# A change to a kernel

A Trainium2 kernel in raw Bass. Each change is traced through the code before it is run; then its result is given, and at the end why.

## The inputs

From the reference program:

~~~python
D_MODEL = 2048
BATCH = 1
SEQ = 256
DEPTH = 1
PLE_DIM = 256
CHUNK = 128
SGU_GROUPS = 8
SGU_GROUP_DIM = 128
SGU_WIDTH = SGU_GROUPS * SGU_GROUP_DIM
SB_HEADS = 8
SB_HEAD_DIM = 128
SB_WIDTH = SB_HEADS * SB_HEAD_DIM
Q_BLOCK = 128
FFN_HIDDEN = ((8 * D_MODEL + 3 * 256 - 1) // (3 * 256)) * 256
EPS = 1e-6
IN_COLS = 2 * SGU_WIDTH + 3 * SB_WIDTH + 2 * D_MODEL
N_MEM = 256
D_MIX = D_MODEL
D_CONV = 3 * D_MIX // 8
D_POOL = 3 * D_MIX // 8
D_XATT = D_MIX // 4
CONV_HEAD_DIM = 128
CONV_HEADS = D_CONV // CONV_HEAD_DIM
CONV_WIDTH = 3
POOL_WINDOWS = (2, 4, 8, 16)
POOL_GROUPS = len(POOL_WINDOWS)
POOL_GROUP_DIM = D_POOL // POOL_GROUPS
XATT_HEADS = 4
XATT_HEAD_DIM = D_XATT // XATT_HEADS
D_FF = ((8 * D_MODEL // 3 + 255) // 256) * 256
FFN_CONV_WIDTH = 3
D_IN = 3 * D_CONV + D_POOL + D_XATT
_drawn_inputs = setup_inputs
def setup_inputs(seed=0):
    out = dict(first_inputs(seed))
    for name, value in second_inputs(seed + 1).items():
        if name != "x":
            out[name + "_2"] = value
    return out
def setup_inputs(seed=0):
    import zlib
    import numpy as np
    out = dict(_drawn_inputs(seed))
    spreads = {}
    factors = {'sgu_norm_g': 4.246,
     'q_norm_g': 6.023,
     'k_norm_g': 6.213,
     'ple_norm_g': 6.022,
     'g_mem_2': 8.0,
     'pool_scale_2': 8.798,
     'ffn_conv_b_2': 26.861,
     'g_ffn_2': 5.13}
    for name, (base, spread) in spreads.items():
        noise = np.random.default_rng([zlib.crc32(name.encode()), seed]).standard_normal(out[name].shape)
        drawn = base * np.exp(spread * noise) if base else spread * noise
        out[name] = __import__('jax').numpy.asarray(drawn.astype(out[name].dtype))
    for name, factor in factors.items():
        out[name] = (out[name] * factor).astype(out[name].dtype)
    return out
~~~

## The kernel

This version passes the check below. Parts that the changes do not touch are left out, as marked.

~~~python
from contextlib import ExitStack
import numpy as np
import concourse.bass as bass
from concourse import mybir
P = 128
T = 256
D = 2048
FF = 5632
KF = FF // P
EPS = 1e-6
RAW = 4
RING = 4
WARM = 16
G = 1024
ALU = mybir.AluOpType
ACT = mybir.ActivationFunctionType
F32 = mybir.dt.float32
FR = mybir.dt.float32r
AX_X = mybir.AxisListType.X
GAINS = (
    ("attn", 16), ("gq", 1), ("gk", 1), ("sgu", 8), ("ffn", 16), ("ple", 16), ("mix", 16), ("mem", 16),
    ("ffn2", 16), ("conv", 18), ("pscale", 6), ("fconv", 264), ("fbias", 88),
    ("inv", 6), ("m4", 6), ("m8", 6), ("m16", 6), ("inv16", 96),
)
COL = {}
for _name, _n in GAINS:
# ... lines 27 to 33 stand in the diff
        self.n = 0
        self.ops = []
        self.waited = {}
    def wait(self, tokens):
        for token in tokens:
            if token is None:
                continue
            if isinstance(token, list):
                self.wait(token)
                continue
            sem, value = token
            if self.waited.get(sem.name, 0) < value:
                self.waited[sem.name] = value
                self.ops.append(lambda e, s=sem, v=value: e.wait_ge(s, v))
    def do(self, fn, *tokens):
        self.wait(tokens)
        self.n += 1
        self.ops.append(lambda e: fn(e).then_inc(self.sem, 1))
        return (self.sem, self.n)
    def plain(self, fn, *tokens):
        self.wait(tokens)
        self.ops.append(fn)
# ... lines 56 to 58 left out
class Loads:
# ... lines 60 to 62 left out
    def load(self, sem, dst, src, *tokens):
        self.count[sem.name] = self.count.get(sem.name, 0) + 16
        self.queue.plain(lambda e: e.dma_start(dst, src).then_inc(sem, 16), *tokens)
        return (sem, self.count[sem.name])
# ... lines 67 to 71 left out
class Chunk:
    def __init__(self, kind, after):
        self.kind = kind
        self.after = after
        self.drained = []
        self.last = None
        self.done = None
def two_block_kernel(nc, t, out):
    with ExitStack() as ctx:
# ... lines 81 to 91 left out
        o_wh = reserve(RING * 4096)
        o_wl = reserve(RING * 4096)
# ... lines 94 to 106 left out
        wh = view("wh", [P, RING, G], o_wh, FR)
        wl = view("wl", [P, RING, G], o_wl, FR)
        X = view("X", [P, 2, D], o_x)
# ... lines 110 to 117 left out
        Y = view("Y", [P, 1024], o_y)
        Z = view("Z", [P, 1024], o_z)
        YF = Y.rearrange("p (c t) -> p c t", c=4)
        YQ = Y.rearrange("p (q g c j) -> p q g c j", q=4, g=2, c=4)
        ZT = Z.rearrange("p (g c j) -> p c g j", g=8, c=4)
        ZA = Z.rearrange("p (g a e) -> p g a e", g=2, a=4)
        TA = tmp[:, 0:1024]
        ST = TA.rearrange("p (b c) -> p b c", b=2)
# ... lines 126 to 151 left out
        K = 1024
# ... lines 153 to 183 left out
        rows2 = view("rows2", [P, 2, 512], o_b + 84 * K)
# ... lines 185 to 192 left out
        act = Queue(sem("s_act"))
        dve = Queue(sem("s_dve"))
        gp = Queue(sem("s_gp"))
        loads = Loads(sp)
# ... lines 197 to 200 left out
        def at(step, fn):
            todo.setdefault(step, []).append(fn)
        def gemm_chunk(src, kind, operand, order, after=None, index=0, bank=None, between=()):
            chunk = Chunk(kind, after)
            if bank is None:
                chunk.before = chunks[-2] if len(chunks) > 1 else None
                chunk.bank = 2 * (len(chunks) % 2)
                chunks.append(chunk)
# ... lines 209 to 211 left out
            for i, k0 in enumerate(order):
                for fn in (f for j, f in between if j == i):
                    fn()
                granules.append((chunk, src[index, i], operand, k0, i == 0, i == len(order) - 1))
            chunk.last = len(granules) - 1
            if after is not None:
                at(chunk.last + RING, lambda s=chunk.last + RING: after(s, chunk))
# ... lines 219 to 224 left out
        def fold(sq, first, *tokens):
            k = dve.do(lambda e: e.tensor_tensor(sq[:, 0:512], sq[:, 0:512], sq[:, 512:1024], ALU.add), *tokens)
# ... lines 227 to 236 left out
        def norm_end(step, norm):
# ... lines 238 to 245 left out
            at(step, root)
            at(step + 1, invert)
        def squares(n, tok, norm):
            for b in range(2):
                norm["sq"] = act.do(lambda e, b=b: e.activation(TB[:, 512 * b:512 * b + 512],
                                                                X[:, b, 512 * n:512 * n + 512], ACT.Square,
# ... lines 252 to 260 left out
        def inverse(r, v, w, *tokens):
            return newton(r, v, w, dve.do(lambda e: e.reciprocal(r, r), *tokens))
        def newton(r, v, w, *tokens):
            k = dve.do(lambda e: e.scalar_tensor_tensor(w, r, -0.5, r, ALU.mult, ALU.mult), *tokens)
            k = dve.do(lambda e: e.tensor_tensor(w, w, v, ALU.mult), k)
            return dve.do(lambda e: e.scalar_tensor_tensor(r, w, 1.5, r, ALU.add, ALU.mult), k)
        def spread(step, j, src, src_tok, gname, dest, free, norm, gap=4):
            got = {}
            def first():
                got["hi"] = []
                for c in range(4 * j, 4 * j + 4):
                    got["hi"].append(act.do(lambda e, c=c: e.activation(dest.hi[:, c, :], src[:, c, :], ACT.Copy,
                                                                        scale=gain(gname, c)), src_tok(), free()))
                got["sq"] = act.do(lambda e: e.activation(TB, src[:, 4 * j:4 * j + 4, :].rearrange("p k t -> p (k t)"),
                                                          ACT.Square), part_tok.get("tb"))
            def second():
                for i, c in enumerate(range(4 * j, 4 * j + 4)):
                    dest.ready[c] = dve.do(lambda e, c=c: e.scalar_tensor_tensor(
                        dest.lo[:, c, :], src[:, c, :], gain(gname, c), dest.hi[:, c, :].bitcast(F32),
                        ALU.mult, ALU.subtract), got["hi"][i])
                got["part"] = part_tok["tb"] = fold(TB, j == 0, got["sq"])
            def third():
                norm_sum(got["part"], norm)
            at(step, first)
            at(step + 1, second)
            if j == 3:
                at(step + gap, third)
                norm_end(step + gap, norm)
        part_tok = {}
        def stage_rows(chunk, dst, scale, *tokens):
            tok = [act.do(lambda e, b=b: e.activation(dst[:, b, :], banks(chunk)[b], ACT.Copy, scale=scale[:, b:b + 1]),
                          chunk.done, *tokens) for b in range(2)]
# ... lines 293 to 312 stand in the diff
        def unfold(s, n, tok, gname, dest, free, norm):
# ... lines 314 to 320 stand in the diff
                    hi = act.do(lambda e, c=c, i=i: e.activation(tiles(dest.hi[:, c:c + 1, :]), ZT[:, i:i + 1],
                                                                 ACT.Copy, scale=gain(gname, c)), g["t"], free())
                    dest.ready[c] = dve.do(lambda e, c=c, i=i: e.scalar_tensor_tensor(
                        tiles(dest.lo[:, c:c + 1, :]), ZT[:, i:i + 1], gain(gname, c),
# ... lines 325 to 331 stand in the diff
        def residual(gname, dest, norm, free, n):
            def after(s, chunk):
                tok = [dve.do(lambda e, b=b: e.tensor_tensor(
                    X[:, b, 512 * n:512 * n + 512], banks(chunk)[b], X[:, b, 512 * n:512 * n + 512], ALU.add),
                    chunk.done, got_mats["x"]) for b in range(2)]
                chunk.drained = list(tok)
                unfold(s, n, tok, gname, dest, free, norm)
            return after
        st_tok = {}
        norm1 = {"rt": RT}
        norm2 = {"rt": RT}
        norm3 = {"rt": RT}
        norm4 = {"rt": RT}
        normm = {"rt": RTM}
        norm5 = {"rt": RT}
        norm6 = {"rt": RT}
        LSET = "natural_log_exp_and_others"
        act.plain(lambda e: e.preload_act_table_set("gelu_apprx_tanh_and_others"))
# ... lines 350 to 354 left out
        t_attn = loads.load(s_attn, cst[:, 0:16], t["cst"][:, 0:16])
        t_x = []
        def load_x(j):
            t_x.append(loads.load(s_in[j], XT[:, 2 * j:2 * j + 2, :], t["xt"][:, 2 * j:2 * j + 2, :]))
# ... lines 359 to 396 left out
        def after_vsgu(n):
            def after(s, chunk):
# ... lines 399 to 402 left out
                def z():
                    for b in range(2):
                        tok.append(act.do(lambda e, b=b: e.activation(VS[:, b, sl], banks(chunk)[b],
                                                                      ACT.Gelu_apprx_tanh, scale=RT[:, b:b + 1]),
                                          chunk.done, norm1["tok"]))
                    chunk.drained = list(tok)
# ... lines 409 to 422 left out
                    for b in range(2):
                        v = VS[:, b, sl].rearrange("p (g c) -> p g c", c=P)
                        vs_tok[n] = dve.do(lambda e, b=b, v=v: e.tensor_tensor(
                            v, v, ss[:, 4 * b:4 * b + 4].unsqueeze(2).broadcast_to([P, 4, P]), ALU.mult), g["r"], tok)
                at(s + 1, a)
                at(s + 2, b)
                at(s + 3, c)
                at(s + 4, d)
            return after
        vs_tok = {}
        u_tok = {}
        def after_u(n):
            def after(s, chunk):
                rows = rows1[n]
                g = {}
                def a():
                    g["u"] = [act.do(lambda e, b=b: e.activation(rows[:, b, :], banks(chunk)[b], ACT.Gelu_apprx_tanh,
                                                                 scale=RT[:, b:b + 1]), chunk.done, norm1["tok"])
# ... lines 441 to 453 stand in the diff
            loads.load(s_misc, WS[:], t["ws"])
            loads.load(s_misc, tri[:], t["tri"])
            got_mats["ident"] = loads.load(s_ident, ident[:], t["ident"])
            got_mats["ws"] = loads.load(s_misc, BS[:], t["bs"].partition_broadcast(P))
        def mask_ws():
            got_mats["wsm"] = dve.do(lambda e: e.tensor_tensor(WS[:], WS[:], tri[:].unsqueeze(1).broadcast_to([P, 8, P]),
                                                               ALU.mult), got_mats["ws"])
        at(20, mask_ws)
        bank_free = {4: None, 5: None, 6: None, 7: None}
        def sgu_pair(step, q):
            bk = 6 + q % 2
            g = {}
            def a():
                for i in range(2):
                    for b in range(2):
                        gg = 2 * q + i
                        g["mm"] = pe.do(lambda e, i=i, b=b, gg=gg: e.matmul(
                            ps[:, bk, i * T + b * P:i * T + b * P + P], VS[:, b, gg * P:(gg + 1) * P], WS[:, gg, :],
                            start=True, stop=True), vs_tok[q // 2], got_mats["wsm"], bank_free[bk])
            def b():
                g["y"] = []
                for i in range(2):
# ... lines 476 to 481 left out
                    g["y"].append(dve.do(lambda e, i=i, gg=gg: e.tensor_tensor(U[:, gg, :], U[:, gg, :],
# ... lines 483 to 490 left out
            at(step, a)
            at(step + 1, b)
            at(step + 2, c)
            at(step + 3, d)
        def after_qk(dst, g_ap, n):
            def after(s, chunk):
                rows = rows1[n]
                g = {}
                def a():
                    g["sq"] = [act.do(lambda e, b=b: e.activation(TB[:, 512 * b:512 * b + 512], banks(chunk)[b],
                                                                  ACT.Square, scale=RT[:, b:b + 1]),
                                      chunk.done, part_tok["tb"]) for b in range(2)]
                def b():
                    k = dve.do(lambda e: e.tensor_reduce(HS, TB.rearrange("p (g c) -> p g c", c=P), AX_X, ALU.add), g["sq"])
                    part_tok["tb"] = k
                    g["s"] = dve.do(lambda e: e.tensor_scalar(HV, HS, 1.0 / P, EPS, ALU.mult, ALU.add), k)
                def c():
                    g["v"] = act.do(lambda e: e.activation(HR, HV, ACT.Sqrt), g["s"])
                def d():
                    k = inverse(HR, HV, HW, g["v"])
                    k = dve.do(lambda e: e.tensor_tensor(
                        HR.rearrange("p (b h) -> p b h", b=2), HR.rearrange("p (b h) -> p b h", b=2),
                        RT.unsqueeze(2).broadcast_to([P, 2, 4]), ALU.mult), k)
                    g["r"] = [dve.do(lambda e, b=b: e.tensor_tensor(
                        rows[:, b, :].rearrange("p (h c) -> p h c", c=P), banks(chunk)[b].rearrange("p (h c) -> p h c", c=P),
                        HR[:, 4 * b:4 * b + 4].unsqueeze(2).broadcast_to([P, 4, P]), ALU.mult), k, rows_tok[n])
# ... lines 517 to 523 stand in the diff
                                                                scale=g_ap), g["t"], got_mats["gq"])
                    qk_tok.append(turned["z"])
                a()
                at(s + 1, b)
# ... lines 528 to 534 stand in the diff
        def after_va(n):
            def after(s, chunk):
                sl = slice(512 * n, 512 * n + 512)
                tok = [act.do(lambda e, b=b: e.activation(VA[:, b, sl], banks(chunk)[b], ACT.Copy,
                                                          scale=RT[:, b:b + 1]), chunk.done) for b in range(2)]
                chunk.drained = list(tok)
                va_tok.extend(tok)
            return after
        sg_tok = {}
        def after_gate(n):
            def after(s, chunk):
                chunk.drained = sg_tok[n] = [act.do(lambda e, b=b: e.activation(
                    SG[:, n, b, :], banks(chunk)[b], ACT.Sigmoid, scale=RT[:, b:b + 1]), chunk.done,
                    vs_tok[1], u_tok[1], rows_tok[1]) for b in range(2)]
            return after
        for n in range(2):
            gemm_chunk(t["w_in"], "N", h1, pairs16, after_vsgu(n), n)
        for n in range(2):
# ... lines 553 to 562 left out
        attention_from = len(granules) + RING + 1
# ... lines 564 to 566 left out
        def head(step, h):
# ... lines 568 to 595 left out
            def f3():
                pe.wait([g["lo"], bank_free[5]])
                for dst, m, src in ((slice(0, T), 1, slice(0, T)), (slice(P, T), 0, slice(T, 384)),
                                    (slice(T, 384), 1, slice(T, 384))):
                    for x in (TH, TL):
                        g["t"] = pe.do(lambda e, dst=dst, m=m, src=src, x=x: e.matmul(
                            ps[:, 5, dst], mats_r[:, m, :], x[:, src], start=x is TH and dst.start != P,
# ... lines 603 to 621 left out
                bank_free[6] = yb.ready[h]
            for i, f in zip((0, 1, 3, 4, 5, 7, 8, 9, 10, 12, 13), (f0, f1, f2, f2a, f2b, f3, f4, f5, f6, f7, f8)):
                at(step + i, f)
        head_tok = {}
        for h in range(8):
            head(attention_from + 7 * h, h)
        def after_ua(n):
            def after(s, chunk):
                chunk.drained = ua_tok[n] = [dve.do(lambda e, b=b: e.tensor_tensor(
                    SG[:, n, b, :], banks(chunk)[b], SG[:, n, b, :], ALU.mult), chunk.done, sg_tok[n]) for b in range(2)]
            return after
        ua_tok = {}
        def after_ub(n):
            def after(s, chunk):
                tok = [dve.do(lambda e, b=b: e.tensor_tensor(ST[:, b, :], banks(chunk)[b], SG[:, 4 + n, b, :], ALU.mult),
                              chunk.done, sg_tok[4 + n], head_tok[("o", 7)], head_tok["lt"], st_tok.get("free"))
                       for b in range(2)]
                chunk.drained = list(tok)
# ... lines 640 to 646 stand in the diff
                    lo = dve.do(lambda e: e.tensor_tensor(
                        tiles(merged.lo[:, 4 * n:4 * n + 4, :]), ZT,
                        tiles(merged.hi[:, 4 * n:4 * n + 4, :]).bitcast(F32), ALU.subtract), hi)
                    turned["z"] = lo
# ... lines 651 to 657 stand in the diff
            gemm_chunk(t["w_up_a"], "N", ya, pairs8, after_ua(n), n)
            gemm_chunk(t["w_up_b"], "N", yb, pairs8, after_ub(n), n)
        for n in range(4):
            gemm_chunk(t["w_o"], "N", merged, pairs16, residual("ffn", x1g, norm2, lambda: last_in.done, n), n)
        def after_ffn1(n):
            def after(s, chunk):
                g = {}
                h0 = T * (n % 2)
                def z():
                    g["s"] = [act.do(lambda e, b=b: e.activation(ST[:, b, h0:h0 + T], banks(chunk)[b][:, 0:T], ACT.Silu,
                                                                 scale=RT[:, b:b + 1]),
                                     chunk.done, norm2["tok"], st_tok.get("free")) for b in range(2)]
                    g["m"] = [dve.do(lambda e, b=b: e.scalar_tensor_tensor(
                        ST[:, b, h0:h0 + T], banks(chunk)[b][:, T:2 * T], RT[:, b:b + 1], ST[:, b, h0:h0 + T], ALU.mult,
# ... lines 672 to 678 stand in the diff
                    g["hi"] = act.do(lambda e: e.copy(tiles(act1.hi[:, c:c + 4, :]), ZT), g["t"])
                def c():
                    c = 2 * n - 2
                    tk = dve.do(lambda e: e.tensor_tensor(tiles(act1.lo[:, c:c + 4, :]), ZT,
                                                          tiles(act1.hi[:, c:c + 4, :]).bitcast(F32), ALU.subtract),
                                g["hi"])
# ... lines 685 to 696 stand in the diff
            last_ffn = gemm_chunk(t["w_ffn_in"], "N", x1g, pairs16, after_ffn1(n), n)
        for n in range(4):
            out1 = gemm_chunk(t["w_ffn_out"], "N", act1, pairs44,
                              residual("ple", x2g, norm3, lambda: last_ffn.done, n), n)
        def late_loads():
            got_mats["pr"] = loads.load(s_late, PR[:], t["p"], out1.done)
            got_mats["mr"] = loads.load(s_mem, MR[:], t["mem"], out1.done)
        late_at = len(granules) + RING
        at(late_at, late_loads)
        def split_p():
            got_mats["phi"] = act.do(lambda e: e.copy(pp.hi[:], PR[:]), got_mats["pr"])
        def split_p2():
            pp.ready[0] = pp.ready[1] = dve.do(lambda e: e.tensor_tensor(pp.lo[:], PR[:], pp.hi[:].bitcast(F32),
                                                                         ALU.subtract), got_mats["phi"])
        at(late_at + 2, split_p)
        at(late_at + 3, split_p2)
        gate_tok = {}
        def after_pgate(n):
            def after(s, chunk):
                def z():
# ... lines 717 to 723 stand in the diff
                def a():
                    tok = [dve.do(lambda e, b=b: e.tensor_tensor(ST[:, b, :], banks(chunk)[b], ST[:, b, :], ALU.mult),
                                  chunk.done, gate_tok[n]) for b in range(2)]
                    chunk.drained = list(tok)
                    bank_free[4] = bank_free[5] = tok
                    xs = X[:, :, 512 * n:512 * n + 512]
                    xt = st_tok["free"] = dve.do(lambda e: e.tensor_tensor(xs, xs, ST, ALU.add), tok)
                    unfold(s + late, n, xt, "mix", x3g, lambda: out1.done, norm4)
                late = 2 if n == 0 else 1
                at(s + late, a)
            return after
        for n in range(4):
            last_pg = gemm_chunk(t["w_ple_gate"], "N", x2g, pairs16, after_pgate(n), n)
            gemm_chunk(t["w_ple"], "N", pp, (0,), after_ple(n), n, 4)
        z_tok = {}
        conv_tok = {}
        def after_z(name, uses, scale, norm):
            def after(s, chunk):
                g = {}
# ... lines 743 to 749 stand in the diff
                    turned["z"] = []
                    for i, (what, j) in enumerate(uses):
                        if what == "u":
                            tok = conv_tok[j] = dve.do(lambda e, i=i, j=j: e.tensor_tensor(
                                tiles(CU[:, j:j + 1, :]), ZT[:, 2 * i:2 * i + 1], ZT[:, 2 * i + 1:2 * i + 2], ALU.mult),
                                g["t"])
                        elif what == "cb":
                            tok = conv_tok[j] = dve.do(lambda e, i=i, j=j: e.tensor_tensor(
                                tiles(CU[:, j:j + 2, :]), ZT[:, 2 * i:2 * i + 2], tiles(CW[:, j:j + 2, :]), ALU.mult),
                                g["t"], conv_tok[j], conv_tok[j + 1])
                        else:
                            tok = act.do(lambda e, i=i, what=what, j=j: e.copy(
                                tiles(what[:, j:j + 2, :]), ZT[:, 2 * i:2 * i + 2]), g["t"])
                            z_tok[name].append(tok)
# ... lines 764 to 770 stand in the diff
            spread(late_at + step, j, MR, lambda: got_mats["mr"], "mem", mg, lambda: out1.done, normm)
        kv_tok = {}
        def after_vx(s, chunk):
            kv_tok["v"] = [act.do(lambda e, b=b: e.activation(VX[:, b, :], banks(chunk)[b], ACT.Copy,
                                                              scale=RTM[:, b:b + 1]), chunk.done, normm["tok"])
                           for b in range(2)]
            chunk.drained = list(kv_tok["v"])
        gemm_chunk(t["w_kv"], "N", mg, pairs16, after_z(99, ((KX, 0), (KX, 2)), RTM, normm), 0)
        kv_last = gemm_chunk(t["w_kv"], "N", mg, pairs16, after_vx, 1)
        CW = Z2[:, 0:6, :]
# ... lines 781 to 788 stand in the diff
            pr = TA[:, 0:512]
            pt = TA[:, 512:1024]
            g = {}
            def f0():
                for b in range(2):
                    g["z"] = pe.do(lambda e, b=b: e.matmul(ps[:, 4, b * T:(b + 1) * T], Z1[:, h, b * P:(b + 1) * P],
                                                           KX[:, h, :], start=True, stop=True),
                                   z_tok[0], z_tok[99], bank_free[4])
            def f1():
                m = dve.do(lambda e: e.tensor_reduce(mx, ps[:, 4, :].rearrange("p (b m) -> p b m", b=2), AX_X, ALU.max),
                           g["z"])
                n_ = dve.do(lambda e: e.tensor_scalar(nb, mx, -SC, None, ALU.mult), m, xt_tok.get("e"))
                for b in range(2):
                    g["e"] = act.do(lambda e, b=b: e.activation(pr[:, b * T:(b + 1) * T], ps[:, 4, b * T:(b + 1) * T],
                                                                ACT.Exp, bias=nb[:, b:b + 1], scale=SC,
                                                                accum_out=sums[:, b:b + 1]),
                                    n_, xt_tok.get("t"), xt_tok.get("r"))
                bank_free[4] = xt_tok["e"] = g["e"]
# ... lines 807 to 833 left out
            for i, f in zip((0, 1, 3, 5, 6, 8, 9), (f0, f1, f2, f3, f4, f5, f6)):
                at(step + i, f)
        for h in range(4):
            xhead(x_at + 7 * h, h)
# ... lines 838 to 841 left out
        def pool_tile(step, i):
# ... lines 843 to 845 left out
            def a():
                k0 = dve.do(lambda e: e.tensor_tensor(W1[:, 1:], v[:, 1:], v[:, 0:T - 1], ALU.add),
# ... lines 848 to 851 left out
            def widen(which):
                for f in which:
                    src, dst, sh = g["at"]
                    g["k"] = [
                        dve.do(lambda e, src=src, dst=dst, sh=sh, f=f: e.scalar_tensor_tensor(
                            dst[:, sh:], src[:, 0:T - sh], gain(f, i), src[:, sh:], ALU.mult, ALU.add), g["k"]),
                        dve.do(lambda e, src=src, dst=dst, sh=sh: e.tensor_copy(dst[:, 0:sh], src[:, 0:sh]))]
                    g["at"] = (dst, src, 2 * sh)
            def a3():
                src = g["at"][0]
                inv16 = cst[:, COL["inv16"] + 16 * i:COL["inv16"] + 16 * i + 16]
                k2 = dve.do(lambda e: e.tensor_tensor(scr, src[:, 0:16], inv16, ALU.mult), g["k"])
                k3 = dve.do(lambda e: e.scalar_tensor_tensor(v[:, 16:], src[:, 16:], gain("inv", i), v[:, 16:],
# ... lines 865 to 867 left out
            def b():
                g["hi"] = act.do(lambda e: e.copy(pool.hi[:, i, :], v), g["v"], kv_last.done)
# ... lines 870 to 872 left out
            at(step, a)
            at(step + 1, lambda: widen(flags[1:]))
            at(step + 2, a3)
            at(step + 3, b)
            at(step + 4, c)
        for i in range(6):
            pool_tile(pool_at + 3 * i, i)
        def conv_taps(step, j):
            g = {}
            def a():
                g["o"] = act.do(lambda e: e.activation(CW[:, j, :], CU[:, j, :], ACT.Copy, scale=gain("conv", 12 + j)),
                                conv_tok[j])
            def b():
                o = dve.do(lambda e: e.scalar_tensor_tensor(CW[:, j, 1:], CU[:, j, 0:T - 1], gain("conv", 6 + j),
                                                            CW[:, j, 1:], ALU.mult, ALU.add), g["o"])
                conv_tok[j] = dve.do(lambda e: e.scalar_tensor_tensor(CW[:, j, 2:], CU[:, j, 0:T - 2], gain("conv", j),
                                                                      CW[:, j, 2:], ALU.mult, ALU.add), o)
            at(step, a)
            at(step + 1, b)
        def conv_split(step, j):
            g = {}
            def a():
                g["hi"] = act.do(lambda e: e.copy(mix.hi[:, j:j + 2, :], CU[:, j:j + 2, :]), conv_tok[j])
            def b():
                mix.ready[j] = mix.ready[j + 1] = dve.do(lambda e: e.tensor_tensor(
                    mix.lo[:, j:j + 2, :], CU[:, j:j + 2, :], mix.hi[:, j:j + 2, :].bitcast(F32), ALU.subtract), g["hi"])
            at(step, a)
            at(step + 1, b)
        z_uses = ((("u", 1), ("u", 2)), (("u", 3), ("u", 4)), (("u", 5), ("cb", 0)), (("cb", 2), ("cb", 4)))
        for n in range(4):
# ... lines 903 to 912 stand in the diff
                for c in range(3):
                    src = bk[c // 2][:, (c % 2) * T:(c % 2 + 1) * T]
                    m = 6 + 3 * q + c
                    hi = dve.do(lambda e, src=src, m=m, c=c: e.tensor_scalar(mix.hi[:, m, :], src,
                                                                             gain("pscale", 3 * q + c), None,
                                                                             ALU.mult), chunk.done)
                    mix.ready[m] = dve.do(lambda e, src=src, m=m, c=c: e.scalar_tensor_tensor(
                        mix.lo[:, m, :], src, gain("pscale", 3 * q + c), mix.hi[:, m, :].bitcast(F32),
                        ALU.mult, ALU.subtract), hi)
                chunk.drained = [mix.ready[6 + 3 * q + 2]]
                bank_free[chunk.bank] = bank_free[chunk.bank + 1] = chunk.drained
            return after
        def pool_product(q):
            gemm_chunk(t["pool_w"], "P", pool, (3 * q,), after_pool(q), q, 4)
        pool_product(0)
        for n in range(4):
            gemm_chunk(t["w_out"], "N", mix, MIX_ORDER, residual("ffn2", x4g, norm5, lambda: None, n), n,
                       between=((2, lambda: pool_product(1)),) if n == 0 else ())
        def after_ffn2(n):
            def after(s, chunk):
                C = TB.rearrange("p (k t) -> p k t", k=4)
                g = {}
# ... lines 935 to 941 stand in the diff
                def a():
                    g["f"] = act.do(lambda e: e.copy(tiles(YF), ZT), g["t"])
                    g["c"] = [act.do(lambda e, c=c: e.activation(C[:, c, :], YF[:, c, :], ACT.Identity,
                                                                 scale=gain("fconv", 176 + 4 * n + c),
                                                                 bias=gain("fbias", 4 * n + c)), g["f"], part_tok["tb"])
                              for c in range(4)]
                    turned["z"] = g["f"]
                def b():
                    g["o"] = []
                    for c in range(4):
                        o = dve.do(lambda e, c=c: e.scalar_tensor_tensor(
                            C[:, c, 1:], YF[:, c, 0:T - 1], gain("fconv", 88 + 4 * n + c), C[:, c, 1:],
                            ALU.mult, ALU.add), g["c"][c])
                        g["o"].append(o)
                    for c in range(4):
                        g["o"][c] = dve.do(lambda e, c=c: e.scalar_tensor_tensor(
                            C[:, c, 2:], YF[:, c, 0:T - 2], gain("fconv", 4 * n + c), C[:, c, 2:],
                            ALU.mult, ALU.add), g["o"][c])
                    turned["y"] = [g["c"], g["o"]]
                def c_():
                    g["s"] = act.do(lambda e: e.activation(TB[:, 0:512], TB[:, 0:512], ACT.Silu), g["o"])
                def d():
                    g["m"] = dve.do(lambda e: e.tensor_tensor(TB[:, 0:512], TB[:, 0:512], TB[:, 512:1024], ALU.mult),
                                    g["s"])
                def f():
                    g["hi"] = act.do(lambda e: e.copy(hi, TB[:, 0:512]), g["m"])
                def h():
# ... lines 969 to 979 stand in the diff
        fin = {}
        def load_gf():
            fin["gf"] = loads.load(s_gf, GF[:], t["gfin"].partition_broadcast(P), last_up.done)
        at(len(granules) + RING, load_gf)
        def store(b, c0, c1, tok):
            fin["out"] = loads.load(s_out, out[:, b, c0:c1], X[:, b, c0:c1], tok)
        def after_down(n):
            def after(s, chunk):
                sl = slice(512 * n, 512 * n + 512)
                tok = [dve.do(lambda e, b=b: e.tensor_tensor(X[:, b, sl], banks(chunk)[b], X[:, b, sl], ALU.add),
                              (chunk.half, chunk.done)[b]) for b in range(2)]
                chunk.drained = list(tok)
                if n < 3:
                    def a():
                        squares(n, tok, norm6)
                    def b():
                        fin[n] = dve.do(lambda e: e.tensor_tensor(
                            X[:, :, sl], X[:, :, sl], GF[:, sl].unsqueeze(1).broadcast_to([P, 2, 512]), ALU.mult),
# ... lines 998 to 1003 left out
                sq = [act.do(lambda e, b=b: e.activation(TB[:, 512 * b:512 * b + 512], X[:, b, sl], ACT.Square,
                                                         accum_out=SUMS[:, b, n:n + 1]), tok[b]) for b in range(2)]
                norm6["sq"] = sq[1]
                gained = dve.do(lambda e: e.tensor_tensor(X[:, 0, sl], X[:, 0, sl], GF[:, sl], ALU.mult), sq[0])
                rows_root(norm6)
                rows_invert(norm6)
                def by_dve(b, c0, c1):
                    store(b, c0, c1, dve.do(lambda e: e.tensor_scalar(X[:, b, c0:c1], X[:, b, c0:c1], RT[:, b:b + 1], None,
                                                                      ALU.mult), norm6["tok"], gained, fin[2]))
                def by_act(b, c0, c1):
                    store(b, c0, c1, act.do(lambda e: e.activation(X[:, b, c0:c1], X[:, b, c0:c1], ACT.Copy,
# ... lines 1015 to 1019 left out
                store(1, 1536, 2048, dve.do(lambda e: e.scalar_tensor_tensor(
                    X[:, 1, sl], X[:, 1, sl], RT[:, 1:2], GF[:, sl], ALU.mult, ALU.mult), norm6["tok"]))
# ... lines 1022 to 1030 left out
        def fetch(i):
            slot = i % RAW
            in_tok[i] = loads.load(s_slot[slot], raw[:, slot, :], granules[i][1], lo_tok[i - RAW] if i >= RAW else None)
        def multiply(i):
            chunk, _, operand, k0, first, last = granules[i]
            r = i % RING
            bk = banks(chunk)
            need = [lo_tok[i]]
            if first and chunk.before is not None:
                assert chunk.before.drained
                need.append(chunk.before.drained)
# ... lines 1042 to 1051 left out
            if chunk.kind == "N":
                order = [(a, b) for a in range(2) for b in range(2)]
                if last:
                    order.sort(key=lambda ab: ab[1])
                for a, b in order:
# ... lines 1057 to 1062 left out
                    stop = last and a == 1
                    mms += [(bk[b], x_hi, w_hi, start, False), (bk[b], x_hi, w_lo, False, False),
                            (bk[b], x_lo, w_hi, False, stop)]
            else:
                opened = set()
                for n, (k, c, wi) in enumerate(tiles):
# ... lines 1069 to 1073 left out
                    stop = last and all(c2 != c for _, c2, _ in tiles[n + 1:])
# ... lines 1075 to 1085 left out
            chunk.done = pe_tok[i]
        def load_rows(q):
            got_mats["x"] = loads.load(s_x, X[:, :, 512 * q:512 * q + 512], t["x"][:, :, 512 * q:512 * q + 512])
        def load_constants():
            got_mats["cst"] = loads.load(s_cst, cst[:, 16:NCONST], t["cst"][:, 16:NCONST])
            got_mats["raw"] = loads.load(s_mats, mats_in[:], t["mats"])
# ... lines 1092 to 1099 left out
        steps = max(max(todo) + 1, total + RING)
        s = 0
        while s < steps or todo:
            if s == 0:
                for fn in todo.pop(0):
                    fn()
# ... lines 1106 to 1109 left out
            elif s < total:
                free = pe_tok[s - RING] if s >= RING else None
                r, slot = s % RING, s % RAW
                hi = act.do(lambda e, r=r, slot=slot: e.copy(wh[:, r, :], raw[:, slot, :]), in_tok[s], free)
# ... lines 1114 to 1120 left out
            while s in todo:
                for fn in todo.pop(s):
                    fn()
            assert not any(k <= s for k in todo)
            if 0 <= s - RING + 1 < total:
                multiply(s - RING + 1)
# ... lines 1127 to 1156 left out
def kernel(**inputs):
# ... lines 1158 to 1191 left out
    arrays = {
# ... lines 1193 to 1202 left out
        "w_out": stream(i["w_out_2"][0], [k // 2 for k in MIX_ORDER]),
# ... lines 1204 to 1213 left out
~~~

## The check

Each version is built for the chip and then run in the instruction-level simulator with its race detector on. The run must end, and the outputs must be finite and agree with the reference within bounds. A version can fail by a data race, a semaphore race, a deadlock, NaN or inf, wrong values, a read of memory that it has not written, or a refusal by the build. The simulator fills memory that was never written with NaN and refuses most reads of bytes that still belong to an earlier tile.

## Change 1, to the kernel above

~~~diff
--- before.py
+++ after.py
@@ -27,7 +27,7 @@
     COL[_name] = sum(n for _, n in GAINS[:len(COL)])
 NCONST = sum(n for _, n in GAINS)
 POOL_TILES = ((0, 0), (0, 1), (1, 0), (1, 1), (1, 2), (2, 1), (2, 2))
-MIX_ORDER = (12, 14, 0, 6, 8, 2, 10, 4)
+MIX_ORDER = (12, 14, 0, 6, 8, 10, 2, 4)
 class Queue:
     def __init__(self, sem):
         self.sem = sem
@@ -293,20 +293,28 @@
             chunk.drained = list(tok)
             return tok
         turned = {"n": 0, "y": [], "z": []}
-        def turn(src, *tokens):
+        def turn(step, src, steps, *tokens):
             sem_ = s_turn[turned["n"] % 4]
             turned["n"] += 1
             for b in range(2):
                 done = dve.do(lambda e, b=b: e.transpose(YQ[:, :, b].rearrange("p q c j -> p c q j"),
                                                          src[:, b, :].rearrange("p (c q j) -> p c q j", c=4, q=4)),
                               *tokens, turned["y"])
+            turned["rows"] = done
+            moved = turned["y"] = []
+            free = turned["z"]
+            def move(a):
+                for q in range(4):
+                    token = loads.load(sem_, ZA[32 * q:32 * q + 32, :, a, :],
+                                       Y[32 * a:32 * a + 32, 256 * q:256 * q + 256].rearrange("p (g e) -> p g e", g=2),
+                                       done, free)
+                if a == 3:
+                    moved.append(token)
             for a in range(4):
-                for q in range(4):
-                    moved = loads.load(sem_, ZA[32 * q:32 * q + 32, :, a, :],
-                                       Y[32 * a:32 * a + 32, 256 * q:256 * q + 256].rearrange("p (g e) -> p g e", g=2),
-                                       done, turned["z"])
-            turned["y"] = [moved]
-            turned["rows"] = done
+                if a * steps < 4:
+                    move(a)
+                else:
+                    at(step + a * steps // 4, lambda a=a: move(a))
             return moved
         def tiles(x):
             return x.rearrange("p c (g j) -> p c g j", g=8)
@@ -314,7 +322,7 @@
             g = {}
             def a():
                 squares(n, tok, norm)
-                g["t"] = turn(X[:, :, 512 * n:512 * n + 512], tok)
+                g["t"] = turn(s + 1, X[:, :, 512 * n:512 * n + 512], 2, tok)
             def b():
                 for i in range(4):
                     c = 4 * n + i
@@ -325,7 +333,7 @@
                         tiles(dest.hi[:, c:c + 1, :]).bitcast(F32), ALU.mult, ALU.subtract), hi)
                 turned["z"] = [hi, dest.ready[c]]
             at(s + 1, a)
-            at(s + 4, b)
+            at(s + 5, b)
             if n == 3:
                 at(s + 3, lambda: rows_root(norm))
                 at(s + 4, lambda: rows_invert(norm))
@@ -441,13 +449,13 @@
                               for b in range(2)]
                     chunk.drained = g["u"]
                 def b():
-                    g["t"] = turn(rows, g["u"])
+                    g["t"] = turn(s + 1, rows, 2, g["u"])
                     rows_tok[n] = turned["rows"]
                 def c():
                     u_tok[n] = turned["z"] = act.do(lambda e: e.copy(tiles(U[:, 4 * n:4 * n + 4, :]), ZT), g["t"])
                 a()
                 at(s + 1, b)
-                at(s + 4, c)
+                at(s + 5, c)
             return after
         rows_tok = {}
         def load_sgu():
@@ -517,7 +525,7 @@
                         for b in range(2)]
                     chunk.drained = g["r"]
                 def f():
-                    g["t"] = turn(rows, g["r"])
+                    g["t"] = turn(s + 4, rows, 4, g["r"])
                     rows_tok[n] = turned["rows"]
                 def h():
                     turned["z"] = act.do(lambda e: e.activation(tiles(dst[:, 4 * n:4 * n + 4, :]), ZT, ACT.Copy,
@@ -528,7 +536,7 @@
                 at(s + 2, c)
                 at(s + 3, d)
                 at(s + 4, f)
-                at(s + 7, h)
+                at(s + 10, h)
             return after
         qk_tok = []
         va_tok = []
@@ -640,7 +648,7 @@
                 m = dve.do(lambda e: e.tensor_tensor(ST, ST, SG[:, n, :, :], ALU.add), tok, ua_tok[n])
                 g = {}
                 def a():
-                    g["t"] = turn(ST, m)
+                    g["t"] = turn(s + 1, ST, 2, m)
                     st_tok["free"] = turned["rows"]
                 def b():
                     hi = act.do(lambda e: e.copy(tiles(merged.hi[:, 4 * n:4 * n + 4, :]), ZT), g["t"])
@@ -651,7 +659,7 @@
                     for c in range(4 * n, 4 * n + 4):
                         merged.ready[c] = lo
                 at(s + 1, a)
-                at(s + 4, b)
+                at(s + 5, b)
             return after
         pairs8 = (0, 2, 4, 6)
         for n in range(4):
@@ -672,7 +680,7 @@
                         ALU.mult), g["s"][b], chunk.done) for b in range(2)]
                     chunk.drained = g["s"] + g["m"]
                 def a():
-                    g["t"] = turn(ST, g["m"])
+                    g["t"] = turn(s + 1, ST, 4, g["m"])
                     st_tok["free"] = turned["rows"]
                 def b():
                     c = 2 * n - 2
@@ -685,12 +693,11 @@
                     turned["z"] = tk
                     for k in range(c, c + 4):
                         act1.ready[k] = tk
-                d = 2 if n == 0 else 0
-                at(s + d, z)
+                z()
                 if n % 2:
                     at(s + 1, a)
-                    at(s + 4, b)
-                    at(s + 5, c)
+                    at(s + 7, b)
+                    at(s + 8, c)
             return after
         pairs44 = tuple(range(0, 44, 2))
         for n in range(22):
@@ -717,7 +724,7 @@
                     chunk.drained = gate_tok[n] = [act.do(lambda e, b=b: e.activation(
                         ST[:, b, :], banks(chunk)[b], ACT.Sigmoid, scale=RT[:, b:b + 1]), chunk.done, norm3["tok"],
                         st_tok["free"]) for b in range(2)]
-                at(s + (2 if n == 0 else 0), z)
+                z()
             return after
         def after_ple(n):
             def after(s, chunk):
@@ -743,7 +750,7 @@
                 def a():
                     g["st"] = stage_rows(chunk, rows2, scale, norm["tok"], rows2_tok.get("free"))
                 def b():
-                    g["t"] = turn(rows2, g["st"])
+                    g["t"] = turn(s + 1, rows2, 2, g["st"])
                     rows2_tok["free"] = turned["rows"]
                 def c():
                     z_tok[name] = []
@@ -764,7 +771,7 @@
                         turned["z"].append(tok)
                 at(s, a)
                 at(s + 1, b)
-                at(s + 4, c)
+                at(s + 5, c)
             return after
         rows2_tok = {}
         for j, step in enumerate((7, 13, 21, 26)):
@@ -781,8 +788,8 @@
         CU = Z2[:, 6:12, :]
         z_first = (((Z1, 0), (Z1, 2)), ((Z1, 4), (Z1, 6)), ((Z1, 8), ("u", 0)))
         first_z = [gemm_chunk(t["w_in2"], "N", x3g, pairs16, after_z(n, z_first[n], RT, norm4), n) for n in range(3)]
-        x_at = first_z[0].last + RING + 5
-        pool_at = first_z[2].last + RING + 5
+        x_at = first_z[0].last + RING + 6
+        pool_at = first_z[2].last + RING + 6
         SC = float(P) ** -0.5
         xt_tok = {}
         def xhead(step, h):
@@ -903,10 +910,10 @@
             ch = gemm_chunk(t["w_in2"], "N", x3g, pairs16, after_z(3 + n, z_uses[n], RT, norm4), 3 + n)
             for i, (what, j) in enumerate(z_uses[n]):
                 if what == "u":
-                    conv_taps(ch.last + RING + 5 + i, j)
+                    conv_taps(ch.last + RING + 6 + i, j)
                 else:
-                    conv_split(ch.last + RING + 5, j)
-        conv_taps(first_z[2].last + RING + 5, 0)
+                    conv_split(ch.last + RING + 6, j)
+        conv_taps(first_z[2].last + RING + 6, 0)
         def after_pool(q):
             def after(s, chunk):
                 bk = banks(chunk)
@@ -935,7 +942,7 @@
                 def z():
                     g["st"] = stage_rows(chunk, ST, RT, norm5["tok"], st_tok.get("free"))
                 def y():
-                    g["t"] = turn(ST, g["st"])
+                    g["t"] = turn(s + 1, ST, 4, g["st"])
                     st_tok["free"] = turned["rows"]
                 hi = act2.hi[:, 2 * n:2 * n + 2, :].rearrange("p k t -> p (k t)")
                 lo = act2.lo[:, 2 * n:2 * n + 2, :].rearrange("p k t -> p (k t)")
@@ -969,11 +976,10 @@
                     tk = dve.do(lambda e: e.tensor_tensor(lo, TB[:, 0:512], hi.bitcast(F32), ALU.subtract), g["hi"])
                     act2.ready[2 * n] = act2.ready[2 * n + 1] = tk
                     part_tok["tb"] = tk
-                w = 3 if n == 0 else 0
-                at(s + w, z)
-                at(s + w + 1, y)
+                z()
+                at(s + 1, y)
                 for i, fn in enumerate((a, b, c_, d, f, h)):
-                    at(s + w + 4 + i, fn)
+                    at(s + 7 + i, fn)
             return after
         for n in range(22):
             last_up = gemm_chunk(t["w_up2"], "N", x4g, pairs16, after_ffn2(n), n)
~~~

### Trace

1. The hunks, in order.
- `MIX_ORDER`: 10 now precedes 2; touches the `w_out` stream and the order of reading `mix`.
- `turn`: gains `step`, `steps`; `turned["y"]` becomes a list filled by `move(3)`; moves Y to ZA on `s_turn[n % 4]` are deferred; `free` captures `turned["z"]`.
- `unfold`: steps=2, `b` at s+5; `rows_root` s+3 and `rows_invert` s+4 unchanged.
- `after_u`, `after_ub`, `after_z`: steps=2, reader of ZT at s+5.
- `after_qk`: turn at s+4, steps=4, `h` at s+10.
- `after_ffn1`: steps=4, `b` s+7, `c` s+8; `z` called at once (delay 2 removed).
- `after_pgate`: `z` at once (delay 2 removed).
- `x_at`, `pool_at`, `conv_taps`, `conv_split`: one step later.
- `after_ffn2`: `z` at once (delay 3 removed), steps=4, chain from s+7.

2. Move schedule. steps=2: a=0,1 give 0,2 <4 and run at once; a=2,3 run at step+1. steps=4: a=0 at once, a=1,2,3 at step+1..step+3. Readers come at s+5 against last move s+2 (steps=2), s+10 against s+7 (qk), s+7 against s+4 (ffn). `moved` is filled before `g["t"]` is passed to `wait`, which handles lists. The token after 16 loads is the cumulative count, 256 on first use, so it covers all sixteen DMAs.

3. Does a `turn` start before the previous reader set `turned["z"]`, or with `turned["y"]` empty? A `pairs16` chunk has 8 granules, so `after` calls are 8 steps apart. qk: turn s+4, `h` s+10, next turn s+12. unfold: turn s+1, `b` s+5, next s+9 or later. ffn1: turns only on odd n, 16 apart. Block two `after_z`: `c` s+5, next turn s+9. ua/ub: 4+4 granules, 8 apart. All clear.

4. ffn2: turn s+1; a s+7, b s+8, c_ s+9, d s+10, f s+11, h s+12. The next chunk has s'=s+8: `z` at s+8 writes ST, waiting on `st_tok["free"]`; its turn at s+9 waits on `turned["y"] = [g["c"], g["o"]]`, set at s+8, and `turned["z"]` from s+7. Next `a` at s+15 waits on `part_tok["tb"]` from s+12. YF is written after `g["t"]`, so the deferred moves have read Y. Closed.

5. The removed delay in ffn1. `z` reads `norm2["tok"]`. Let L be the last granule of the last `w_o` chunk; its `after` runs at s=L+4, `rows_invert` at L+8. ffn chunk 0 ends at L+8, so its `after` runs at L+12. The token exists from L+8, taking `rows_invert` as its setter (that body is left out). The same arithmetic gives `norm5` for ffn2.

6. Do multiplies meet a missing `ready`? `multiply(s - RING + 1)` runs granule i at step i+3, after the todo. Residual n=3: `b` at s+5=L+9 sets `ready[12..15]`. The next chunk's pair 12 is granule L+7, multiplied at L+10. One step spare. `merged` follows the same pattern: L+9 against L+10.
act1: last chunk n=21, `c` at L+12 sets 40..43; pair 40 is granule L+21. act2: `h` at L+16 sets 42,43; granule L+22. Fine.

7. `after_pgate` n=0. L ends `w_ffn_out`; the gate chunk is L+1..L+8, `after` at L+12; `norm3` inverted at L+8. `st_tok["free"]` holds the last ffn1 turn. ple chunk 0 is granule L+9, `after` at L+13, `a` at L+15 with `gate_tok[0]` set at L+12. `unfold(s + late)` turns at L+16, `b` L+20. For n=1: gate `after` L+21 waits on `st_tok["free"]` from L+15; ple `after` L+22, `a` L+23, turn L+24. Ordered.

8. Last ple. Let E be ple chunk 3's granule; `after` E+4, `a` E+5, turn E+6, `b` E+10, invert E+9. The `w_kv` chunk 0 spans E+1..E+8; `after_z(99)` at E+12, turn E+13, `c` E+17. Chunk 1 ends E+16. `w_in2` chunk 0 spans E+17..E+24, well after `x3g.ready`; its turn at E+29, `c` at E+33. `x_at` = E+24+4+6 = E+34, after `z_tok[0]`. `pool_at` is likewise one step behind `c` of chunk 2.

9. conv tokens. `conv_taps` at last+10+i follows `c` at last+9. Chunk n=2: `c` reads `conv_tok[0]`, `[1]` from taps long done; "u",5 taps at last+10, `b` last+11. Chunk n=3 `c` at last+17 reads `conv_tok[2..5]`, all tap tokens. `conv_split` at last+10, `b` last+11.

10. `mix.ready` timing. Let M be the last granule of `w_in2`. `mix.ready[2..5]` are set at M+11. Granules: pool 0 at M+1, pair 12 M+2, pair 14 M+3, pool 1 M+4 (`between` index 2), pair 0 M+5, 6 M+6, 8 M+7, 10 M+8, 2 M+9, 4 M+10. Pair 2 multiplies at M+12, after M+11; the old order would give M+11. Pair 10 multiplies at M+11; pool 1 `after` runs at M+8 and sets 9..11; pair 8 multiplies at M+10. The weight stream uses the same `MIX_ORDER`.

11. Pool tiles shifted. With F ending first_z[2], M=F+32, `pool_at`=F+10; tile 5 starts F+25 and ends F+29. Pool product 1 multiplies at M+7. Heads: `x_at`=F-6; head 3 starts F+15, ends F+24=M-8. In time for pairs 12, 14.

12. Attention after the later `h`. `attention_from` is unchanged, while `h` moves three steps later. The chunk order of `w_in` (lines 553 to 562) and the `qk_tok` wait in `head` are left out. `attention_from` = last+1+4+1 = last+6. If at least one chunk follows the last qk chunk, `h` is at last-8+14 = last+6 at the latest, appended at a later time than `head`'s f0 in the same step. With va and gate chunks (several of them) defined after qk, the margin is likely wide; this cannot be closed from printed lines.

13. Deferred moves on the sync queue. They wait on `done` and `free`, both from instructions already issued on DVE and ACT; `Queue.wait` dedups after `move(0)`. Since a=0 is immediate, no new blocking wait is added; the fetch waits that the later moves now stand behind are also on instructions traced earlier, so no cycle arises. A semaphore of `s_turn` is reused four turns later, after readers have waited for its full count and later turns waited on those readers. The Trainium skill's "DMA: Bandwidth & Descriptors" warns that a shared semaphore can be met by another in-flight DMA; here only the full cumulative count is awaited, and no other group on it is in flight.

14. RT overwrite. `rows_invert` of a later norm is not moved; the earlier `z` calls read RT behind `norm["tok"]`, and reading earlier only widens the gap to the next overwrite. Y reads by deferred moves against the next transpose: guarded by the filled `turned["y"]`, per step 3. qk after u: u turn s+1, `c` s+5, next qk turn s+12.

15. Drained assertions. Earlier `z` sets `chunk.drained` sooner, which helps `assert chunk.before.drained`. qk sets it at s+3 as before.

16. Weighing. No fault is shown by the printed lines. The riskiest new access is the deferred DMA write of ZA and read of Y, closed by `free = turned["z"]` and `moved.append(token)` ahead of every reader. The unseen qk-to-attention margin remains the open risk. The forecast is a pass.

Verdict before the run: it passes the check (chance of passing: 77 in 100).

### Result

The version passed the check. It also gave the right result on a Trainium2 chip.

## Why change 1 passed

A near version failed with a data race:

~~~text
RaceCondition: Single-core race (core 0)
WRITE(Y_60) without proper synchronization with prior op WRITE(Y_60) which is DVE instruction #1261, but this WRITE is only synchronized with DVE instructions through #1258.
Prior Instruction I-9097 : DVE StreamTranspose wait:S[s_turn1]>=3072 out=[dt.float32@Y_60_set:[[1024, 128], [32, 4], [256, 4], [1, 32]]] in=[dt.float32@tmp_58_set:[[2048, 128], [1, 512]]]  update:S[s_dve]++1
Current Instruction I-5567 : ACT TensorCopy wait:S[s_turn1]>=3072 out=[dt.float32@Y_60_set:[[1024, 128], [1, 1024]]] in=[dt.float32@Z_61_set:[[1024, 128], [32, 4], [128, 8], [1, 32]]]  update:S[s_act]++1
~~~

From that version to this one:

~~~diff
--- before.py
+++ after.py
@@ -694,6 +694,5 @@
                     for k in range(c, c + 4):
                         act1.ready[k] = tk
-                d = 2 if n == 0 else 0
-                at(s + d, z)
+                z()
                 if n % 2:
                     at(s + 1, a)
@@ -726,5 +725,5 @@
                         ST[:, b, :], banks(chunk)[b], ACT.Sigmoid, scale=RT[:, b:b + 1]), chunk.done, norm3["tok"],
                         st_tok["free"]) for b in range(2)]
-                at(s + (2 if n == 0 else 0), z)
+                z()
             return after
         def after_ple(n):
@@ -940,10 +939,9 @@
             def after(s, chunk):
                 C = TB.rearrange("p (k t) -> p k t", k=4)
-                w = 3 if n == 0 else 0
                 g = {}
                 def z():
                     g["st"] = stage_rows(chunk, ST, RT, norm5["tok"], st_tok.get("free"))
                 def y():
-                    g["t"] = turn(s + w + 1, ST, 4, g["st"])
+                    g["t"] = turn(s + 1, ST, 4, g["st"])
                     st_tok["free"] = turned["rows"]
                 hi = act2.hi[:, 2 * n:2 * n + 2, :].rearrange("p k t -> p (k t)")
@@ -979,8 +977,8 @@
                     act2.ready[2 * n] = act2.ready[2 * n + 1] = tk
                     part_tok["tb"] = tk
-                at(s + w, z)
-                at(s + w + 1, y)
+                z()
+                at(s + 1, y)
                 for i, fn in enumerate((a, b, c_, d, f, h)):
-                    at(s + w + 7 + i, fn)
+                    at(s + 7 + i, fn)
             return after
         for n in range(22):
~~~

The tightest place is `after_ffn2`, where `Y` is both the target of the DVE transpose in `turn` and the target of `e.copy(tiles(YF), ZT)`. The rule comes from the code: besides the tokens of its source, `turn` waits only on what `turned["y"]` and `turned["z"]` hold when it is called, so `a` and `b` of one chunk must be traced before the next chunk's turn. Chunks are 8 steps apart. With `z()` and `at(s + 1, y)`, `a` runs at s+7, `b` sets `turned["y"] = [g["c"], g["o"]]` at s+8, and the next turn at s+9 waits on it.

The near version kept `w = 3 if n == 0 else 0` with `at(s + w + 7 + i, fn)`. For n=0, `a` falls at s+10, after chunk 1's turn at s+9. In `turned["y"]` that transpose finds only chunk 0's `moved` token, the same one `g["t"]` gives the copy. Hence I-9097 (StreamTranspose from `tmp`) and I-5567 (TensorCopy from `Z`) both wait `S[s_turn1]>=3072` and both write `Y` unordered. 3072 is 12 × 256, likely turn 45 counted from zero, the first of ffn2 (four qk turns assumed, lines left out).

The original had the same delay, protected by `s + w + 4 + i`: `b` at s+8. The Trainium skill's "Trainium Architecture — The Big Picture" states that engines synchronize only through semaphores.

The trace in hindsight. Step 4 decided it: `b` at s+8 sets `turned["y"]` before the next turn at s+9, a margin of one step. Step 5 showed that removing the ffn2 delay is safe, but not that it is required: with it `a` lands at s+10. Step 16 ranked the deferred moves riskiest rather than this reuse of `Y`.

Steps 5, 12 and 14 rested on left-out lines (the setter of `norm2["tok"]`, the `w_in` chunk order), as did step 6's order for `act2`. The pass settles step 12's open doubt about the qk-to-attention margin.

To carry over. When a change moves later the step that publishes a shared wait token, add up the steps for any specially delayed first trip and check that the token is set before the next trip's writer of the same buffer reads it.
